# A change to a kernel

A Trainium2 kernel in raw Bass. Each change is traced through the code before it is run; then its result is given, and at the end why.

## The inputs

From the reference program:

~~~python
D_MODEL = 1024
BATCH = 1
SEQ = 256
DEPTH = 2
ATTN_HEADS = 8
ATTN_HEAD_DIM = 64
ATTN_V_DIM = 2 * ATTN_HEAD_DIM
ATTN_WIDTH = ATTN_HEADS * ATTN_V_DIM
Q_BLOCK = 128
NUM_BUCKETS = 32
MAX_DISTANCE = 128
SSM_INNER = 2 * D_MODEL
SSM_HEAD_DIM = 64
SSM_HEADS = SSM_INNER // SSM_HEAD_DIM
SSM_GROUPS = 4
SSM_STATE = 128
SSM_CONV = 5
SSM_CHUNK = 128
SSM_CONV_CH = SSM_INNER + 2 * SSM_GROUPS * SSM_STATE
MOE_GROUPS = 4
MOE_EXPERTS_PER_GROUP = 8
MOE_EXPERTS = MOE_GROUPS * MOE_EXPERTS_PER_GROUP
MOE_TOPK = 2
MOE_FF = 512
MOE_BLOCK = 128
Q_COLS = ATTN_HEADS * 2 * ATTN_HEAD_DIM
K_COLS = ATTN_HEADS * 2 * ATTN_HEAD_DIM
V_COLS = ATTN_WIDTH
Z_COLS = SSM_INNER
XBC_COLS = SSM_CONV_CH
DT_COLS = 2 * SSM_HEADS
GATE_COLS = D_MODEL
SPLITS = list(np.cumsum([Q_COLS, K_COLS, V_COLS, Z_COLS, XBC_COLS, DT_COLS, GATE_COLS]))
IN_COLS = Q_COLS + K_COLS + V_COLS + Z_COLS + XBC_COLS + DT_COLS + 2 * GATE_COLS
RMS_EPS = 1e-6
_drawn_inputs = setup_inputs
def setup_inputs(seed: int = 0) -> dict:
    key = jax.random.key(seed)
    ks = jax.random.split(key, 26)
    f32 = jnp.float32
    L = DEPTH
    def nrm(k, shape, scale):
        return jax.random.normal(k, shape, f32) * scale
    dt0 = jnp.exp(jax.random.uniform(ks[9], (L, 2, SSM_HEADS), f32, math.log(1e-3), math.log(1e-1)))
    return {
        "x": nrm(ks[0], (BATCH, SEQ, D_MODEL), 1.0),
        "norm1_g": 1.0 + nrm(ks[1], (L, D_MODEL), 0.02),
        "w_in": nrm(ks[2], (L, D_MODEL, IN_COLS), D_MODEL ** -0.5),
        "qk_norm_g": 1.0 + nrm(ks[3], (L, 2, ATTN_HEAD_DIM), 0.02),
        "lambda_qk": nrm(ks[4], (L, 4, ATTN_HEAD_DIM), 0.1),
        "attn_head_norm_g": 1.0 + nrm(ks[5], (L, ATTN_V_DIM), 0.02),
        "rel_bias": nrm(ks[6], (NUM_BUCKETS, ATTN_HEADS), 0.5),
        "conv_w": nrm(ks[7], (L, SSM_CONV, SSM_CONV_CH), SSM_CONV ** -0.5),
        "conv_b": nrm(ks[8], (L, SSM_CONV_CH), 0.02),
        "dt_bias": dt0 + jnp.log(-jnp.expm1(-dt0)),
        "a_log": jnp.log(jax.random.uniform(ks[10], (L, 2, SSM_HEADS), f32, 1.0, 16.0)),
        "d_skip": 1.0 + nrm(ks[11], (L, SSM_HEADS), 0.1),
        "ssm_norm_g": 1.0 + nrm(ks[12], (L, SSM_INNER), 0.02),
        "w_attn_out": nrm(ks[13], (L, ATTN_WIDTH, D_MODEL), ATTN_WIDTH ** -0.5),
        "w_ssm_out": nrm(ks[14], (L, SSM_INNER, D_MODEL), SSM_INNER ** -0.5),
        "w_out": nrm(ks[15], (L, D_MODEL, D_MODEL), D_MODEL ** -0.5),
        "norm2_g": 1.0 + nrm(ks[16], (L, D_MODEL), 0.02),
        "w_router_group": nrm(ks[17], (L, D_MODEL, MOE_GROUPS), D_MODEL ** -0.5),
        "b_router_group": nrm(ks[18], (L, MOE_GROUPS), 0.01),
        "w_router_expert": nrm(ks[19], (L, D_MODEL, MOE_EXPERTS), D_MODEL ** -0.5),
        "b_router_expert": nrm(ks[20], (L, MOE_EXPERTS), 0.01),
        "w_exp_gate": nrm(ks[21], (L, MOE_EXPERTS, D_MODEL, MOE_FF), D_MODEL ** -0.5),
        "w_exp_up": nrm(ks[22], (L, MOE_EXPERTS, D_MODEL, MOE_FF), D_MODEL ** -0.5),
        "w_exp_down": nrm(ks[23], (L, MOE_EXPERTS, MOE_FF, D_MODEL), MOE_FF ** -0.5),
    }
def setup_inputs(seed=0):
    import zlib
    import numpy as np
    out = dict(_drawn_inputs(seed))
    spreads = {}
    factors = {'b_router_group': 3.927}
    for name, (base, spread) in spreads.items():
        noise = np.random.default_rng([zlib.crc32(name.encode()), seed]).standard_normal(out[name].shape)
        drawn = base * np.exp(spread * noise) if base else spread * noise
        out[name] = jnp.asarray(drawn.astype(out[name].dtype))
    for name, factor in factors.items():
        out[name] = (out[name] * factor).astype(out[name].dtype)
    return out
~~~

## The kernel

This version passes the check below. Parts that the changes do not touch are left out, as marked.

~~~python
from contextlib import ExitStack
import numpy as np
import concourse.bass as bass
from concourse import mybir
F32 = mybir.dt.float32
F32R = mybir.dt.float32r
BF16 = mybir.dt.bfloat16
I32 = mybir.dt.int32
ALU = mybir.AluOpType
ACT = mybir.ActivationFunctionType
AX = mybir.AxisListType.X
P = 128
D = 1024
DEPTH = 2
TT = 2
KD = D // P
COLS = 512
HEADS, HD = 8, 64
SSM_HEADS, SSM_GROUPS, STATE = 32, 4, 128
GH = SSM_HEADS // SSM_GROUPS
INNER = 2 * D
CONV = 5
EXPERTS, GROUPS, PER_GROUP, FF = 32, 4, 8, 512
CAP = 64
# ... lines 25 to 30 stand in the diff
EPS = 1e-6
BIG = 1e30
SHARED = 5 * SSM_HEADS + GROUPS + EXPERTS + 4 * HD
SLOTS = 9
RING = 3
ORDER = (4, 5, 1, 2, 7, 8, 0, 3, 6)
BLOCKS = 28
# ... lines 38 to 42 left out
SLOT = KD * COLS
# ... lines 44 to 47 left out
XT = INNER // P
# ... lines 49 to 61 left out
    n = np.abs(rel)
    large = exact + (np.log(np.maximum(n, 1).astype(np.float32) / np.float32(exact))
                     / np.float32(np.log(128 / exact)) * np.float32(half - exact)).astype(np.int32)
    return np.where(rel > 0, half, 0) + np.where(n < exact, n, np.minimum(large, half - 1))
def bucket_onehot():
    width = 2 * TT * P
    oh = np.zeros((BUCKETS, width), np.float32)
# ... lines 69 to 74 stand in the diff
    f = [(("hT", k), 4 + k % 4) for k in range(KD)]
    for b in range(PB):
        f += [(("p", b, t), (2 * b + t) % 4) for t in range(TT)]
        if 1 <= b <= 4:
            f += [(("qkT", b - 1, t), 4 + (2 * b + t) % 4) for t in range(TT)]
        if b == 2:
            f += [(("dtT",), 6)]
# ... lines 82 to 92 left out
    for i in range(ATT + 2):
# ... lines 94 to 106 left out
        for name, _, k in feed(i):
# ... lines 108 to 125 left out
    for j in range(ALL_PAIRS):
# ... lines 127 to 134 left out
        f += [(("y2", j, n), 3 + n) for n in range(2)]
    f += [(("s", ALL_PAIRS - 1, t, n), 5 + n) for t in range(TT) for n in range(2)]
    return f
def block_use():
# ... lines 139 to 141 left out
    f += [(name, n, 1) for name in ("ws", "wa") for n in range(2) for _ in range(2 if name == "ws" else 1)]
# ... lines 143 to 145 left out
def chunk_use():
    table, used = [], 0
    for b in range(BLOCKS):
        for c in range(CHUNKS):
# ... lines 150 to 153 left out
            else:
                used += 1
                table.append(used)
    return table, used
def unit_fills():
    f = [(("xg", k), 5 + k % 3) for k in range(KD)]
    for j in range(PAIRS):
        f += [(("G", j), 7), (("g", j), 0), (("u", j), 1), (("hh", j), 2)]
        f += [(("y2", j, n), 3 + n) for n in range(2)]
# ... lines 163 to 181 left out
class Signal:
    def __init__(self, sem, mixer, unit, step=1, credit=0):
        self.sem, self.mixer, self.unit, self.step, self.credit = sem, mixer, unit, step, credit
    def at(self, ph, k):
        v = k * self.step + self.credit
        if ph.unit is not None:
            return self.sem, v + ph.unit * (self.unit * self.step)
        return self.sem, v + ph.layer * (self.mixer * self.step)
    def up(self, ph):
        ph.made[self] = ph.made.get(self, 0) + 1
        return self.sem, self.step
    def made(self, ph):
        return self.at(ph, ph.made[self])
def encoder(nc, x, columns, shared, w_router, w_dt, w_mix, rel_bias, w_exp_gate, w_exp_up, w_exp_down, out):
# ... lines 196 to 199 left out
    with ExitStack() as ctx:
        def sb(name, shape, dt=F32):
            return ctx.enter_context(nc.sbuf_tensor(name, shape, dt))
        def sig(name, mixer, unit, step=1, credit=0):
            return Signal(ctx.enter_context(nc.semaphore(name)), mixer, unit, step, credit)
        def once(name):
            return ctx.enter_context(nc.semaphore(name))
        PS = ctx.enter_context(nc.psum_tensor("PS", [P, 8, 512], F32))
        WORDS = 6 * SLOT + 4 * D + 2 * D + 3 * 2 * D + 4 * D + HEADS * 384 + 4 * D + 1024 + UNITS_SCAN * P + 8 * TT * EXPERTS + 8 * P
# ... lines 209 to 225 left out
        slot_at = [region(SLOT) for _ in range(6)]
# ... lines 227 to 232 left out
        slot8 = [view(a, KD, COLS) for a in slot_at]
        slot4 = [view(a, FF // P, D) for a in slot_at]
        low8 = [view(a, KD, COLS, dt=F32R) for a in slot_at[:RING]]
        hTl = view(slot_at[3], KD, TT * P, dt=F32R)
        high = view(slot_at[3] + 2048, HIGHS, COLS, dt=F32R)
        Z = view(slot_at[4], TT, INNER)
        BCT = view(slot_at[5], BC, TT * P)
        Btok = view(slot_at[5] + 2048, TT, SSM_GROUPS * STATE)
        qkn = view(slot_at[5] + 3072, TT, COLS)
        ybuf = view(slot_at[5] + 3072, 2, COLS)
# ... lines 243 to 252 left out
        S = view(r_q, TT, PER_GROUP * CAP, dt=F32R)
        XNl = view(r_xn, TT, D, dt=F32R)
        Sg = view(r_q + 1024, TT, PER_GROUP * CAP)
        yeh, yel = (view(r_v + i * 2 * COLS, 2, COLS, dt=F32R) for i in range(2))
# ... lines 257 to 259 left out
        xgT = view(r_x, KD, PER_GROUP * CAP)
# ... lines 261 to 270 left out
        sga, sgm = ([view(r + o, TT, COLS) for r in (r_g, r_w)] for o in (0, 1024))
        junk = view(r_v, 2 * D)
        r_cbt, r_rt = region(UNITS_SCAN * P), region(8 * TT * EXPERTS)
# ... lines 274 to 277 left out
        r_lm = [region(4 * P) for _ in range(2)]
        Lms = [view(r, 4 * P) for r in r_lm]
        dtwh, dtwl = (view(r, KD, 2 * SSM_HEADS, dt=F32R) for r in r_lm)
        lgs = Lms[0][0:GROUPS + EXPERTS, 0:TT * P]
        assert top[0] == WORDS
        stb = sb("stb", [P, COLS])
        dts = stb[0:2 * SSM_HEADS, 0:TT * P]
        silug, hh = Lms
        hhT = stb.rearrange("p (k t) -> p k t", t=P)
        dtw = sb("dtw", [P, KD, 2 * SSM_HEADS])
        wr = sb("wr", [P, KD, GROUPS + EXPERTS])
# ... lines 289 to 295 left out
        iota64 = sb("iota64", [P, CAP])
        dec = sb("dec", [P, EXPERTS])
        maskh = sb("maskh", [P, TT, EXPERTS], BF16)
# ... lines 299 to 309 left out
        o_lq = o_rb + GROUPS + EXPERTS
# ... lines 311 to 318 left out
        parts = Mt[:, 256:448].bitcast(BF16).rearrange("p (c d s h) -> p c d s h", c=TT, d=2, s=3)
        tmp = [Mt[:, i * 128:(i + 1) * 128].rearrange("p (a b) -> p a b", b=64) for i in range(8)]
        rt = view(r_rt, 8 * TT * EXPERTS).rearrange("p (a t e) -> p a t e", t=TT, e=EXPERTS)
        Xd = view(r_rt, COLS)
# ... lines 323 to 326 left out
        r1 = sb("r1", [P, 12, TT])
        rk = sb("rk", [P, TT, EXPERTS])
        gw = sb("gw", [P, TT, EXPERTS])
        sb_logit = sb("logit", [P, TT, GROUPS + EXPERTS])
        flag = sb("flag", [P, 1], I32)
        gcol = sb("gcol", [P, 1])
        cmax = sb("cmax", [P, 1])
# ... lines 334 to 340 stand in the diff
        over_drained = list(zip(*(in_layers(f"over_drained{b}", 0, UNIT_FILLS[b], credit=1) for b in range(8))))
        over_loaded = list(zip(*(in_layers(f"over_loaded{s}", 0, PAIRS, step=16) for s in range(6))))
        over_step = in_layers("over_step", 0, 2)
        over_S = in_layers("over_S", 0, 1)
        over_Sg = in_layers("over_Sg", 0, 1)
        over_yeh = in_layers("over_yeh", 0, 2 * PAIRS)
        high_ready = sig("high_ready", BLOCKS * CHUNKS, 0)
# ... lines 348 to 353 left out
        small_in = sig("small_in", 2, 0, step=16)
        columns_in = sig("columns_in", 1, 0, step=16)
# ... lines 356 to 365 left out
        dtw_in = sig("dtw_in", 1, 0, step=16)
# ... lines 367 to 389 left out
        yeh_ready = sig("yeh_ready", 2 * ALL_PAIRS, 0)
        bt_in = sig("bt_in", 1, 0, step=16)
# ... lines 392 to 406 left out
        def fill(ph, *key):
            bank, n = ph.plan(key)
            sem_ = fills(ph)[bank].up(ph)
            assert ph.made[fills(ph)[bank]] == n, key
            return sem_
        def full(ph, *key):
            bank, n = ph.plan(key)
            return fills(ph)[bank].at(ph, n)
# ... lines 415 to 417 left out
        def free(ph, *key):
            bank, n = ph.plan(key)
            return drains(ph)[bank].at(ph, n - 1)
        def drain(ph, *key):
            bank, _ = ph.plan(key)
            return drains(ph)[bank].up(ph)
        def out_of(ph, *key):
            bank, n = ph.plan(key)
            return drains(ph)[bank].at(ph, n)
        def expert_block(j, kind, e):
            n = 6 * j + 2 * kind + e
# ... lines 429 to 435 stand in the diff
            eng.sem_inc(s_anchor, 1)
        def bank(ph, *key):
            return PS[:, ph.plan(key)[0], :]
        def weights(of, chunk):
            b, c = divmod(chunk, CHUNKS)
            if XB <= b < FB:
                return of[b % RING][:, 4 * (c % 2):4 * (c % 2) + 4, (c // 2) * P:(c // 2 + 1) * P]
# ... lines 443 to 449 left out
        def ds(i, n):
            return bass.ds(i, n) if not isinstance(i, int) else slice(i, i + n)
        def check_made(ph, signals):
            for name, s in signals.items():
                want = s.mixer if ph.unit is None else s.unit
                assert ph.made.get(s, 0) == want, (name, ph.made.get(s, 0), want)
        block = ctx.enter_context(nc.Block())
        @block.sync
        def _(sp):
            sp.dma_start(X, x.rearrange("b (t p) d -> p (b t) d", p=P)).then_inc(s_x, 16)
            sp.dma_start(rel[:, :], rel_bias).then_inc(s_rel, 16)
            sp.dma_start(oh.rearrange("p a b -> p (a b)"), onehot_dram).then_inc(s_rel, 16)
            def channel_vectors(l, ph):
                sp.dma_start(vcols[l][:, :], columns[ds(l, 1)].rearrange("a p c -> p (a c)")
                             ).then_inc(*columns_in.up(ph))
            def vectors(l, ph):
                def lr(a):
                    return a[ds(l, 1)]
                for dst, src in (
                    (bc[:, :], lr(shared).to_broadcast([P, SHARED])),
                    (wr[:, :, :].rearrange("p k c -> p (k c)"), lr(w_router).rearrange("a p c -> p (a c)")),
                ):
                    sp.dma_start(dst, src).then_inc(*small_in.up(ph))
                sp.dma_start(dtw[:, :, :].rearrange("p k c -> p (k c)"), lr(w_dt).rearrange("a p c -> p (a c)")
                             ).then_inc(*dtw_in.up(ph))
            def layer(l, last):
                ph = Phase(l)
                def lr(a):
                    return a[ds(l, 1)]
                blocks = [w_mix[ds(l * BLOCKS + b, 1)].rearrange("a p f -> p (a f)") for b in range(BLOCKS)]
                def load(j, kind, e):
                    n, slot = expert_block(j, kind, e)
                    src = (w_exp_gate, w_exp_up, w_exp_down)[kind][ds(l * EXPERTS + 2 * j + e, 1)]
# ... lines 483 to 488 stand in the diff
                for i, src in enumerate(blocks):
                    if i < RING:
                        sp.wait_ge(*filled[0 if i else 1].at(ph, 0))
                    else:
                        sp.wait_ge(*full(ph, *BLOCK_USE[i - RING]))
                    sp.dma_start(slot8[i % RING].rearrange("p k c -> p (k c)"), src).then_inc(*loaded[i % RING].up(ph))
                    if l == 0 and i == RING - 1:
                        vectors(0, ph)
                    if i == RING + 1:
                        sp.wait_ge(*filled[4].at(ph, 0))
                        sp.wait_ge(s_skew, 16)
                        sp.dma_start(BT, bass.AP(table_dram.tensor, 0, [[1, P], [WIN, HEADS], [1, 384]])
                                     ).then_inc(*bt_in.up(ph))
                    if i == FB + 7:
                        sp.wait_ge(*full(ph, "mT", XT - 1))
                        load(0, 0, 0)
                    if i == FB + 11:
                        sp.wait_ge(*full(ph, "ws", 1, 1))
                        load(0, 0, 1)
                        load(0, 2, 0)
                sp.wait_ge(*full(ph, "wa", 1, 1))
                load(0, 1, 0)
                sp.wait_ge(*full(ph, "wo", 0, 1))
                load(0, 1, 1)
                sp.wait_ge(*full(ph, "wo", 1, 1))
                load(0, 2, 1)
                load(1, 0, 0)
# ... lines 516 to 522 stand in the diff
                        sp.wait_ge(*flag_ready.at(ph, 1))
                        sp.sem_inc(s_anchor, 1)
                        over = sp.value_load(flag[0:1, 0:1], min_val=0, max_val=1)
# ... lines 526 to 531 stand in the diff
                    with sp.Fori(1, PASSES) as b:
                        with sp.Fori(0, GROUPS) as g:
                            unit(Phase(l, (b - 1) * GROUPS + g, g))
                    all_passed(sp, over_drained[l], Phase(l, UNITS - 1))
            def expert(ph, j, s):
                return ds(ph.layer * EXPERTS + ph.group * PER_GROUP + (2 * j + s), 1)
            def gate(ph, j, s):
                sp.dma_start(slot8[4 + s].rearrange("p k f -> p (k f)"), w_exp_gate[expert(ph, j, s)].rearrange("a p f -> p (a f)")
                             ).then_inc(*over_loaded[ph.layer][4 + s].up(ph))
            def up(ph, j, s):
                sp.dma_start(slot8[s].rearrange("p k f -> p (k f)"), w_exp_up[expert(ph, j, s)].rearrange("a p f -> p (a f)")
                             ).then_inc(*over_loaded[ph.layer][s].up(ph))
            def down(ph, j, s):
                sp.dma_start(slot4[2 + s].rearrange("p k f -> p (k f)"), w_exp_down[expert(ph, j, s)].rearrange("a p f -> p (a f)")
                             ).then_inc(*over_loaded[ph.layer][2 + s].up(ph))
            def pair(ph, j):
                for s in range(2):
                    sp.wait_ge(*before(ph, "g", j))
                    gate(ph, j, s)
                for s in range(2):
                    sp.wait_ge(*before(ph, "u", j))
                    up(ph, j, s)
                for s in range(2):
                    sp.wait_ge(*before(ph, "y2", j, 1))
                    down(ph, j, s)
# ... lines 557 to 563 left out
            for t in range(TT):
                for n in range(2):
                    cols = slice(n * COLS, (n + 1) * COLS)
                    sp.wait_ge(*out_of(Phase(DEPTH - 1), "s", ALL_PAIRS - 1, t, n))
                    sp.dma_start(rows[:, t, cols], X[:, t, cols]).then_inc(s_out, 16)
            sp.wait_ge(s_out, 16 * 2 * TT)
        @block.tensor
        def _(pe):
# ... lines 572 to 580 left out
            def keep_busy(count):
                for _ in range(count):
                    pe.matmul(PS[:, 3, :], identb[:, :], maskb[:, 0:1, :].to_broadcast([P, 4, P]),
                              start=True, stop=True, skip_group_check=True)
            def transpose2(ph, src, key):
                pe.wait_ge(*free(ph, *key))
                for t in range(TT):
                    ins = pe.transpose(bank(ph, *key)[:, t * P:(t + 1) * P], src(t), ident[:, :])
                ins.then_inc(*fill(ph, *key))
            def part_product(ph, keys, chunk, k, last, xh, xl):
                if k == 0:
                    for key in keys:
                        pe.wait_ge(*free(ph, *key))
                pe.wait_ge(*low_ready.at(ph, chunk + 1))
                for t, key in enumerate(keys):
                    ts = slice(t * P, (t + 1) * P)
# ... lines 597 to 600 left out
                    if k == last:
                        ins.then_inc(*fill(ph, *key))
                if k < last:
                    ins.then_inc(*chunk_used.up(ph))
            def product(ph, keys, first, blocks, xh, xl, ahead=None, behind=None):
                last = blocks * CHUNKS - 1
                for k in range(blocks * CHUNKS):
                    if ahead:
                        ahead(k)
                    part_product(ph, keys, first * CHUNKS + k, k, last, xh, xl)
                    if behind:
                        behind(k)
            def layer(l):
# ... lines 614 to 620 left out
                def qk_transpose(b):
                    for t in range(TT):
                        pe.wait_ge(*out_of(ph, "p", b, t))
                        pe.wait_ge(*free(ph, "qkT", b, t))
# ... lines 625 to 627 left out
                        ins.then_inc(*fill(ph, "qkT", b, t))
                for b in range(PB):
# ... lines 630 to 633 left out
                    if b == 2:
                        pe.wait_ge(*dtwl_ready.at(ph, 1))
                        pe.wait_ge(*free(ph, "dtT"))
# ... lines 637 to 641 left out
                        ins.then_inc(*fill(ph, "dtT"))
                    if b == 3:
                        pe.wait_ge(*out_of(ph, "dtT"))
                        pe.wait_ge(*free(ph, "dt"))
# ... lines 646 to 648 left out
                        ins.then_inc(*fill(ph, "dt"))
                    if b == 5:
                        pe.wait_ge(*a_ready.at(ph, 1))
                        pe.wait_ge(*free(ph, "ac"))
# ... lines 653 to 658 left out
                        ins.then_inc(*fill(ph, "ac"))
                    if b == 7:
                        pe.wait_ge(*parts_ready.at(ph, 1))
                        pe.wait_ge(*free(ph, "cum"))
                        for c in range(TT):
                            for d in range(2):
                                n = (2 * c + d) * P
                                ins = pe.matmul(PS[0:3 * SSM_HEADS, 6, n:n + P],
                                                parts[:, c, d].rearrange("p s h -> p (s h)"), identb[:, :],
                                                start=True, stop=True)
                        ins.then_inc(*fill(ph, "cum"))
                for c in range(CT + 3):
                    if c < CT:
                        pe.wait_ge(*free(ph, "x", c))
                        o = bank(ph, "x", c)[:, 0:TT * P]
                        for half in range(2):
# ... lines 675 to 682 left out
                            ins.then_inc(*(fill(ph, "x", c) if half else chunk_used.up(ph)))
                    e = c - 3
                    if 0 <= e < XT + SSM_GROUPS:
                        src = us[:, e % 3, :] if e < XT else BCT[:, e - XT, :]
                        pe.wait_ge(*u_ready.at(ph, e + 1))
                        pe.wait_ge(*free(ph, "xT", e))
                        for t in range(TT):
                            ins = pe.transpose(bank(ph, "xT", e)[:, t * P:(t + 1) * P], src[:, t * P:(t + 1) * P],
                                               ident[:, :])
                        ins.then_inc(*fill(ph, "xT", e))
# ... lines 693 to 696 left out
                def decay_sums(i):
                    j, q = i // 2, i % 2
                    c, g = j // SSM_GROUPS, j % SSM_GROUPS
                    pe.wait_ge(*free(ph, "D", j, q))
# ... lines 701 to 712 left out
                    ins.then_inc(*fill(ph, "D", j, q))
                def scores(i):
                    h, qt = i // 2, i % 2
                    pe.wait_ge(*free(ph, "sc", i))
                    if i == 0:
                        pe.wait_ge(*out_of(ph, "xT", XT))
                    for m in range(2):
                        rows = slice(m * HD, (m + 1) * HD)
                        ins = pe.matmul(PS[:, 6 + m, 0:TT * P], qT[rows, h, qt * P:(qt + 1) * P], kT[rows, h, :],
                                        start=True, stop=True)
                    ins.then_inc(*fill(ph, "sc", i))
# ... lines 724 to 734 left out
                for i in range(ATT + 2):
                    j, q = i // 2, i % 2
                    c, g = j // SSM_GROUPS, j % SSM_GROUPS
                    cs = slice(c * P, (c + 1) * P)
                    if i >= 2:
# ... lines 740 to 742 left out
                        pe.wait_ge(*free(ph, "o", e))
# ... lines 744 to 746 left out
                        ins.then_inc(*fill(ph, "o", e))
                    if i < ATT:
# ... lines 749 to 751 left out
                        if i < TT:
                            pe.wait_ge(*free(ph, "cb", i))
# ... lines 754 to 757 left out
                            ins.then_inc(*fill(ph, "cb", i))
                    if q and i < ATT:
                        pe.wait_ge(*out_of(ph, "st", j))
                        pe.wait_ge(*free(ph, "off", j))
                        pe.matmul(bank(ph, "off", j), BCT[:, SSM_GROUPS + g, cs], stb[:, :],
                                  start=True, stop=True).then_inc(*fill(ph, "off", j))
                    if q == 0 and 1 <= j <= UNITS_SCAN:
                        e = j - 1
                        pe.wait_ge(*M_ready.at(ph, 2 * j))
                        pe.wait_ge(*free(ph, "y", e))
# ... lines 768 to 771 left out
                        ins.then_inc(*fill(ph, "y", e))
                    if i == ATT:
                        next_gate(0)
                    if 0 <= i - 1 < ATT:
                        e = i - 1
                        pe.wait_ge(*at_ready.at(ph, e + 1))
                        pe.wait_ge(*free(ph, "aT", e))
# ... lines 779 to 781 left out
                        ins.then_inc(*fill(ph, "aT", e))
# ... lines 783 to 785 left out
                    if q == 0 and i < ATT:
                        pe.wait_ge(*xd_ready.at(ph, j + 1))
                        pe.wait_ge(*free(ph, "st", j))
                        pe.matmul(bank(ph, "st", j), Btok[:, 1 - c, g * P:(g + 1) * P], Xd[:, :],
                                  start=True, stop=True).then_inc(*fill(ph, "st", j))
# ... lines 791 to 807 left out
                def merged_transposes(first):
                    for k in range(first, first + KD // 2):
# ... lines 810 to 825 left out
                def logits(k):
                    if k == 0:
                        pe.wait_ge(*free(ph, "lgT"))
# ... lines 829 to 842 left out
                ins.then_inc(*fill(ph, "lgT"))
                pe.wait_ge(*out_of(ph, "lgT"))
                pe.wait_ge(*free(ph, "lg"))
# ... lines 846 to 848 left out
                ins.then_inc(*fill(ph, "lg"))
                keep_busy(20)
                pe.wait_ge(*mask_ready.at(ph, 1))
                pe.wait_ge(*free(ph, "rank"))
# ... lines 853 to 857 left out
                pe.matmul(PS[:, 1, 64:96], onesb[:, :], msk[:, 1, :], start=False, stop=True
                          ).then_inc(*fill(ph, "rank"))
# ... lines 860 to 870 left out
            def scatter(ph, j, t):
                for n in range(2):
                    pe.wait_ge(*out_of(ph, "y2", j, n))
                    pe.wait_ge(*out_of(ph, "G", j))
                    pe.wait_ge(*free(ph, "s", j, t, n))
                    o, pick_t = bank(ph, "s", j, t, n), Gm[:, t * P:(t + 1) * P]
                    pe.matmul(o, pick_t, yeh[:, n, :], start=True, stop=False)
                    pe.matmul(o, pick_t, yel[:, n, :], start=False, stop=True
                              ).then_inc(*fill(ph, "s", j, t, n))
            def first_pass(ph):
                def gather(h, i):
# ... lines 882 to 884 left out
                    pe.wait_ge(*free(ph, *key))
                    for k in (2 * i, 2 * i + 1):
                        for t in range(TT):
                            for part in (XNh, XNl):
                                ins = pe.matmul(bank(ph, *key)[:, (k % 2) * HALF:(k % 2 + 1) * HALF],
                                                part[:, t, k * P:(k + 1) * P], S2[h % 2][:, t, :],
                                                start=(t == 0 and part is XNh), stop=(t == TT - 1 and part is XNl))
                    ins.then_inc(*fill(ph, *key))
                def first_gather(i, t, part):
                    for k in (2 * i, 2 * i + 1):
                        ins = pe.matmul(bank(ph, "xg", 0, i)[:, (k % 2) * HALF:(k % 2 + 1) * HALF],
                                        part[:, t, k * P:(k + 1) * P], S2[0][:, t, :],
                                        start=(part is XNh and t == 0 and k % 2 == 0),
                                        stop=(part is XNl and t == TT - 1), skip_group_check=True)
# ... lines 899 to 901 left out
                for i in range(4):
                    pe.wait_ge(*free(ph, "xg", 0, i))
                    for t in range(TT):
                        first_gather(i, t, XNh)
                pe.wait_ge(*xnl_ready.at(ph, 1))
                for i in range(4):
                    first_gather(i, 0, XNl)
                pe.wait_ge(*xnl_ready.at(ph, 2))
                for i in range(4):
                    first_gather(i, 1, XNl).then_inc(*fill(ph, "xg", 0, i))
# ... lines 912 to 928 stand in the diff
                    for i in gathered(j):
                        gather(h + 1, i)
                    pe.wait_ge(*out_of(ph, "u", j))
                    pe.wait_ge(*free(ph, "hh", j))
                    for k in range(FF // P):
                        ins = pe.transpose(PS[:, 2, k * P:(k + 1) * P], hh[:, k * P:(k + 1) * P], ident[:, :])
                    ins.then_inc(*fill(ph, "hh", j))
# ... lines 936 to 939 left out
                    pe.wait_ge(*free(ph, "G", j))
                    for t in range(TT):
                        pe.transpose(PS[:, 7, t * P:(t + 1) * P], S2[h % 2][:, t, at:at + P].bitcast(F32), ident[:, :])
                    for t in range(TT):
                        ins = pe.matmul(PS[:, 7, TT * P:TT * P + 2], S2[h % 2][:, t, at:at + P].bitcast(F32),
                                        gw[:, t, 2 * j:2 * j + 2],
# ... lines 946 to 961 stand in the diff
                        over = pe.value_load(flag[0:1, 0:1], min_val=0, max_val=1)
                for t in range(TT):
                    scatter(ph, ALL_PAIRS - 1, t)
                return over
            def unit(ph):
                pe.wait_ge(*over_S[ph.layer].at(ph, 1))
                for k in range(KD):
                    pe.wait_ge(*free(ph, "xg", k))
                    for t in range(TT):
                        for part in (XNh, XNl):
                            ins = pe.matmul(bank(ph, "xg", k), part[:, t, k * P:(k + 1) * P], S[:, t, :],
                                            start=(t == 0 and part is XNh), stop=(t == TT - 1 and part is XNl))
                    ins.then_inc(*fill(ph, "xg", k))
# ... lines 975 to 977 left out
                for j in range(PAIRS):
                    for name, first in (("g", 4), ("u", 0)):
                        pe.wait_ge(*over_loaded[ph.layer][first].at(ph, j + 1))
                        pe.wait_ge(*over_loaded[ph.layer][first + 1].at(ph, j + 1))
                        pe.wait_ge(*free(ph, name, j))
                        for k in range(KD):
                            for s in range(2):
                                ins = pe.matmul(bank(ph, name, j)[s * CAP:(s + 1) * CAP, :],
                                                xgT[:, k, (2 * j + s) * CAP:(2 * j + s + 1) * CAP],
                                                slot8[first + s][:, k, :], start=(k == 0), stop=(k == KD - 1))
                        ins.then_inc(*fill(ph, name, j))
# ... lines 989 to 991 left out
                    pe.wait_ge(*free(ph, "hh", j))
                    for k in range(FF // P):
                        ins = pe.transpose(PS[:, 2, k * P:(k + 1) * P], hh[:, k * P:(k + 1) * P], ident[:, :])
                    ins.then_inc(*fill(ph, "hh", j))
                    if j:
                        scatter(ph, j - 1, 1)
                    pe.wait_ge(*free(ph, "G", j))
# ... lines 999 to 1003 left out
                    ins.then_inc(*fill(ph, "G", j))
# ... lines 1005 to 1007 left out
                    for n in range(2):
                        pe.wait_ge(*free(ph, "y2", j, n))
                        for k in range(FF // P):
                            for s in range(2):
                                ins = pe.matmul(PS[s * CAP:(s + 1) * CAP, 3 + n, :],
                                                hhT[:, k, s * CAP:(s + 1) * CAP],
                                                slot4[2 + s][:, k, n * COLS:(n + 1) * COLS],
                                                start=(k == 0), stop=(k == FF // P - 1))
                        ins.then_inc(*fill(ph, "y2", j, n))
# ... lines 1017 to 1022 left out
        def _(act):
# ... lines 1024 to 1027 left out
            def cast(ph, first, count):
                for chunk in range(first, first + count):
                    b, c = divmod(chunk, CHUNKS)
                    if c == 0:
                        act.wait_ge(*loaded[b % RING].at(ph, b // RING + 1))
                    if chunk >= HIGHS:
                        act.wait_ge(*chunk_free(ph, chunk))
                    nc.scalar.activation(highs(chunk), weights(slot8, chunk), ACT.Copy).then_inc(*high_ready.up(ph))
# ... lines 1036 to 1039 left out
            def layer(l):
# ... lines 1041 to 1044 left out
                for t in range(TT):
                    if l:
                        for n in range(2):
                            act.wait_ge(*out_of(Phase(l - 1), "s", ALL_PAIRS - 1, t, n))
# ... lines 1049 to 1067 left out
                for b in range(PB):
# ... lines 1069 to 1078 left out
                    for t in range(TT):
                        act.wait_ge(*full(ph, "p", b, t))
                        if b < 4:
                            if b:
                                act.wait_ge(*rs_in.at(ph, 1 + b))
                            nc.scalar.activation(sq[:, t * COLS:(t + 1) * COLS], bank(ph, "p", b, t), ACT.Square
                                                 ).then_inc(*sumsq.up(ph))
                        elif b == 4:
                            nc.scalar.activation(V[:, t, 0:COLS], bank(ph, "p", b, t), ACT.Copy
                                                 ).then_inc(*drain(ph, "p", b, t))
                        else:
                            nc.scalar.activation(Z[:, t, (b - 5) * COLS:(b - 4) * COLS], bank(ph, "p", b, t),
# ... lines 1091 to 1141 left out
                for i in range(ATT + 2):
# ... lines 1143 to 1150 left out
                    if i < ATT:
# ... lines 1152 to 1156 left out
                        for d, to in enumerate((Lms[i % 2], PS[:, 5, :])):
                            for n in range(4):
                                hc = d * SSM_HEADS + g * GH + q * 4 + n
                                ns = slice(n * P, (n + 1) * P)
                                ins = nc.scalar.activation(to[:, ns], PS[:, 4 + d, ns], ACT.Exp,
# ... lines 1162 to 1181 left out
                    for name, b, k in (() if i else tuple(feed(-1))) + tuple(feed(i)):
                        cast(ph, b * CHUNKS + k + HIGHS, 1)
                        if k == CHUNKS - 1:
                            for t in range(TT):
                                dst = {"v1": V[:, t, COLS:], "ga": sga[0][:, t, :], "gm": sgm[0][:, t, :]}[name]
# ... lines 1187 to 1207 left out
                def sigmoid(name, to):
                    for t in range(TT):
                        act.wait_ge(*full(ph, name, 1, t))
                        nc.scalar.activation(to[:, t, :], bank(ph, name, 1, t), ACT.Sigmoid
# ... lines 1212 to 1280 left out
            def gate(ph, j):
                act.wait_ge(*full(ph, "g", j))
                act.wait_ge(*free(ph, "u", j))
                nc.scalar.activation(silug, PS[:, 0, :], ACT.Silu).then_inc(*drain(ph, "g", j))
            def rest(ph, j):
                yeh_done = yeh_ready if ph.unit is None else over_yeh[ph.layer]
                act.wait_ge(*full(ph, "hh", j))
                act.wait_ge(*before(ph, "y2", j, 1))
# ... lines 1289 to 1291 left out
                act.wait_ge(*free(ph, "y2", j, 1))
# ... lines 1293 to 1301 left out
                for n in range(2):
                    act.wait_ge(*full(ph, "y2", j, n))
# ... lines 1304 to 1315 left out
        def _(dve):
# ... lines 1317 to 1339 left out
            def layer(l):
# ... lines 1341 to 1344 left out
                def rsqrt(n, count, width, done=None):
                    var, half, y, a, r = (st[:, o:o + n] for o in (0, 16, 32, 48, 64))
                    v.tensor_scalar(var, var, 1.0 / width, EPS, ALU.mult, ALU.add).then_inc(*rs_in.up(ph))
# ... lines 1348 to 1645 left out
                v.tensor_scalar(flag[:, :], cmax[:, :], float(CAP), None, ALU.is_gt).then_inc(*flag_ready.up(ph))
# ... lines 1647 to 1693 left out
            def scaled_low(ph, j):
                yeh_done = yeh_ready if ph.unit is None else over_yeh[ph.layer]
                dve.wait_ge(*out_of(ph, "G", j))
                for n in range(2):
                    dve.wait_ge(*full(ph, "y2", j, n))
                    dve.wait_ge(*yeh_done.at(ph, 2 * j + n + 1))
                    v.scalar_tensor_tensor(out=yel[:, n, :], in0=PS[:, 3 + n, :], scalar=gcol[:, 0:1],
                                           in1=yeh[:, n, :], op0=ALU.mult, op1=ALU.subtract
                                           ).then_inc(*drain(ph, "y2", j, n))
# ... lines 1703 to 1735 left out
        def _(pool):
# ... lines 1737 to 1835 left out
def blocked(w):
    n, rows, cols = w.shape
    b = w.reshape(n, rows // D, KD, P, cols // COLS, COLS).transpose(0, 4, 1, 3, 2, 5)
    return b.reshape(n, -1, P, KD * COLS)
def laid_out(inputs):
# ... lines 1841 to 1856 left out
    parts = [main[:, 0:5], main[:, 6:10], main[:, 10:16], main[:, 5:6], ga[:, 0:1], gm[:, 0:1], ga[:, 1:], gm[:, 1:],
# ... lines 1858 to 1882 left out
~~~

## The check

Each version is built for the chip and then run in the instruction-level simulator with its race detector on. The run must end, and the outputs must be finite and agree with the reference within bounds. A version can fail by a data race, a semaphore race, a deadlock, NaN or inf, wrong values, a read of memory that it has not written, or a refusal by the build. The simulator fills memory that was never written with NaN and refuses most reads of bytes that still belong to an earlier tile. The race detector takes semaphore waits and drains, with what follows from them, as order. Queue order serves between TensorE's matmuls and transposes, except in the row-tile case below; on another engine it does not order a compute instruction's write after an earlier compute instruction's read, whatever the distance. It also counts as data races, when nothing orders them, two engines on one PSUM bank and 32-partition quadrant, reads included; two matmuls from different row tiles of one tiling mode into one bank and quadrant; and two Pool instructions in which different Q7 cores both read or both write the same 16 partitions, the cores being counted from each operand's start partition. A wait on an engine's compute instruction covers its earlier compute instructions. Most reads of SBUF or PSUM bytes last written under another tensor's name are refused, padding included.

## Change 1, to the kernel above

~~~diff
--- before.py
+++ after.py
@@ -25,6 +25,7 @@
 PAIRS = PER_GROUP // 2
 ALL_PAIRS = EXPERTS // 2
 HALF = 4 * 64
+QUARTERS = 4
 HALVES = EXPERTS // 4
 PASSES = TT * P // CAP
 BUCKETS = 32
@@ -69,6 +70,10 @@
     for j in range(width - 1):
         oh[int(bucket(np.array(TT * P - 1 - j))), j] = 1.0
     return oh
+def parts_of(n):
+    if n >= 6 * ALL_PAIRS - 4:
+        return 0
+    return {SLOTS: 4, SLOTS + 1: 4, SLOTS + 2: 2, SLOTS + 3: 2}.get(n, 1)
 def gathered(j):
     return (2 * (j % 2), 2 * (j % 2) + 1) if j // 2 + 1 < HALVES else ()
 def mixer_fills():
@@ -334,7 +339,10 @@
         filled = [sig(f"filled{b}", MIX_FILLS[b], 0, credit=1) for b in range(8)]
         drained = [sig(f"drained{b}", MIX_FILLS[b], 0, credit=1) for b in range(8)]
         ring_loads = [len(range(s, BLOCKS, RING)) if s < RING else 0 for s in range(SLOTS)]
-        loaded = [sig(f"loaded{s}", ring_loads[s] + len(range(ORDER.index(s), 6 * ALL_PAIRS, SLOTS)), 0, step=16) for s in range(SLOTS)]
+        loaded = [sig(f"loaded{s}", ring_loads[s] + sum(parts_of(n) for n in range(ORDER.index(s), 6 * ALL_PAIRS, SLOTS)), 0,
+                      step=16) for s in range(SLOTS)]
+        tail_loaded = [[sig(f"tail_loaded{kind}_{i}", 2, 0, step=16) for i in range(QUARTERS)] for kind in (1, 2)]
+        quarter_used = sig("quarter_used", QUARTERS, 0)
         def in_layers(name, *how, **more):
             return [sig(f"{name}_{i}", *how, **more) for i in range(DEPTH)]
         over_filled = list(zip(*(in_layers(f"over_filled{b}", 0, UNIT_FILLS[b], credit=1) for b in range(8))))
@@ -429,7 +437,7 @@
             return n, ORDER[n % SLOTS]
         def here(ph, j, kind, e):
             n, slot = expert_block(j, kind, e)
-            return loaded[slot].at(ph, ring_loads[slot] + n // SLOTS + 1)
+            return loaded[slot].at(ph, ring_loads[slot] + sum(parts_of(m) for m in range(n % SLOTS, n + 1, SLOTS)))
         def all_passed(eng, of, ph):
             for b in range(8):
                 eng.wait_ge(*of[b].at(ph, of[b].mixer if ph.unit is None else of[b].unit))
@@ -483,6 +491,12 @@
                     to = (slot4 if kind == 2 else slot8)[slot]
                     sp.dma_start(to.rearrange("p k f -> p (k f)"), src.rearrange("a p f -> p (a f)")
                                  ).then_inc(*loaded[slot].up(ph))
+                def load_part(n, part, parts, signal=None):
+                    slot, width = ORDER[n % SLOTS], SLOT // parts
+                    cols = slice(part * width, (part + 1) * width)
+                    src = (w_exp_gate, w_exp_up, w_exp_down)[n % 6 // 2][ds(l * EXPERTS + 2 * (n // 6) + n % 2, 1)]
+                    sp.dma_start(slot8[slot].rearrange("p k f -> p (k f)")[:, cols], src.rearrange("a p f -> p (a f)")[:, cols]
+                                 ).then_inc(*(signal or loaded[slot]).up(ph))
                 def used(n):
                     j, kind = n // 6, n % 6 // 2
                     return full(ph, *(("g", j), ("u", j), ("y2", j, 1))[kind])
@@ -516,7 +530,15 @@
                 load(1, 0, 1)
                 sp.wait_ge(*full(ph, "lgT"))
                 load(1, 1, 0)
-                for n in range(SLOTS, 6 * ALL_PAIRS):
+                for part in range(4):
+                    sp.wait_ge(*(quarter_used.at(ph, part + 1) if part < 3 else full(ph, "g", 0)))
+                    for n in (SLOTS, SLOTS + 1):
+                        load_part(n, part, 4)
+                for part in range(2):
+                    sp.wait_ge(*(full(ph, "u", 0) if part else quarter_used.at(ph, 4)))
+                    for n in (SLOTS + 2, SLOTS + 3):
+                        load_part(n, part, 2)
+                for n in range(SLOTS + 4, 6 * ALL_PAIRS - 4):
                     sp.wait_ge(*used(n - SLOTS))
                     load(n // 6, n % 6 // 2, n % 2)
                     if n == 2 * SLOTS:
@@ -526,6 +548,13 @@
                         if not last:
                             channel_vectors(l + 1, Phase(l + 1))
                             vectors(l + 1, Phase(l + 1))
+                for kind in (1, 2):
+                    first = 6 * (ALL_PAIRS - 1) + 2 * kind
+                    for n in (first, first + 1):
+                        sp.wait_ge(*used(n - SLOTS))
+                    for part in range(QUARTERS):
+                        for n in (first, first + 1):
+                            load_part(n, part, QUARTERS, tail_loaded[kind - 1][part])
                 check_made(ph, {f"loaded{s}": loaded[s] for s in range(SLOTS)})
                 with sp.If(over > 0):
                     all_passed(sp, filled, ph)
@@ -912,17 +941,23 @@
                 for j in range(ALL_PAIRS):
                     h, at = j // 2, (j % 2) * 2 * CAP
                     for kind, name in enumerate(("g", "u")):
-                        pe.wait_ge(*here(ph, j, kind, 0))
-                        pe.wait_ge(*here(ph, j, kind, 1))
+                        last_up = kind == 1 and j == ALL_PAIRS - 1
+                        if not last_up:
+                            pe.wait_ge(*here(ph, j, kind, 0))
+                            pe.wait_ge(*here(ph, j, kind, 1))
                         pe.wait_ge(*free(ph, name, j))
                         for k in range(KD):
                             if kind == 0 and j % 2 == 0 and k % 2 == 0:
                                 pe.wait_ge(*out_of(ph, "xg", h, k // 2))
+                            if last_up and k % 2 == 0:
+                                pe.wait_ge(*tail_loaded[0][k // 2].at(ph, 2))
                             for e in range(2):
                                 ins = pe.matmul(bank(ph, name, j)[e * CAP:(e + 1) * CAP, :],
                                                 xgT2[h % 2][:, k, at + e * CAP:at + (e + 1) * CAP],
                                                 slot8[expert_block(j, kind, e)[1]][:, k, :],
                                                 start=(k == 0), stop=(k == KD - 1))
+                            if j == 0 and k in ((1, 3, 5) if kind == 0 else (3,)):
+                                ins.then_inc(*quarter_used.up(ph))
                         ins.then_inc(*fill(ph, name, j))
                     if j:
                         scatter(ph, j - 1, 0)
@@ -946,16 +981,27 @@
                                         start=(t == 0), stop=(t == TT - 1))
                     ins.then_inc(*fill(ph, "G", j))
                     pe.wait_ge(*out_of(ph, "hh", j))
-                    for e in range(2):
-                        pe.wait_ge(*here(ph, j, 2, e))
-                    for n in range(2):
-                        pe.wait_ge(*free(ph, "y2", j, n))
+                    def down(n, k):
+                        for e in range(2):
+                            ins = pe.matmul(PS[e * CAP:(e + 1) * CAP, 3 + n, :], hhT[:, k, e * CAP:(e + 1) * CAP],
+                                            slot4[expert_block(j, 2, e)[1]][:, k, n * COLS:(n + 1) * COLS],
+                                            start=(k == 0), stop=(k == FF // P - 1))
+                        if k == FF // P - 1:
+                            ins.then_inc(*fill(ph, "y2", j, n))
+                    if j < ALL_PAIRS - 1:
+                        for e in range(2):
+                            pe.wait_ge(*here(ph, j, 2, e))
+                        for n in range(2):
+                            pe.wait_ge(*free(ph, "y2", j, n))
+                            for k in range(FF // P):
+                                down(n, k)
+                    else:
+                        for n in range(2):
+                            pe.wait_ge(*free(ph, "y2", j, n))
                         for k in range(FF // P):
-                            for e in range(2):
-                                ins = pe.matmul(PS[e * CAP:(e + 1) * CAP, 3 + n, :], hhT[:, k, e * CAP:(e + 1) * CAP],
-                                                slot4[expert_block(j, 2, e)[1]][:, k, n * COLS:(n + 1) * COLS],
-                                                start=(k == 0), stop=(k == FF // P - 1))
-                        ins.then_inc(*fill(ph, "y2", j, n))
+                            pe.wait_ge(*tail_loaded[1][k].at(ph, 2))
+                            for n in range(2):
+                                down(n, k)
                     if j == ALL_PAIRS // 2:
                         pe.wait_ge(*flag_ready.at(ph, 1))
                         pe.sem_inc(s_anchor, 1)
~~~

### Trace

1. The diff, hunk by hunk.
 - `QUARTERS = 4`, plus a new module function `parts_of(n)`: how many DMAs feed `loaded` for load n.
 - Totals of `loaded[s]` become sums of `parts_of`. New semaphores: 8 in `tail_loaded` (unit count 2, step 16), and `quarter_used` (4 per layer).
 - `here` uses the same sums.
 - `load_part` is added on SP. It writes a column range of `slot8[slot]`.
 - Loads 9 to 12 are split, with finer waits. The ordinary loop now runs over n = 13..91.
 - Loads 92 to 95 go in quarters to `tail_loaded`.
 - TensorE: waits for the last "u" move into the k loop, and `quarter_used` is raised at pair 0.
 - TensorE: the last pair's down product becomes k-outer, n-inner, on banks 3 and 4.

2. Slot map. With `ORDER = (4, 5, 1, 2, 7, 8, 0, 3, 6)`:
 - n=0,1 (g, pair 0) are in slots 4,5; n=2,3 (u, pair 0) in slots 1,2.
 - n=9 (9%6=3, up of expert 3) reuses slot 4. n=10 (down) uses slot 5, n=11 (down) slot 1, n=12 (g, pair 2) slot 2.
 - n=92,93 (up, pair 15) are in slots 1,2, and n=94,95 (down, pair 15) in 7,8.

3. Is a quarter overwritten before TensorE has read it? `load_part(n, part, 4)` writes words part*1024 to part*1024+1023. `slot8` is [8, 512], so that is k = 2*part and 2*part+1.
 - TensorE raises `quarter_used` on the e=1 matmul at k=1, 3 and 5 of g, giving 1, 2, 3. Part 0 waits 1, part 1 waits 2, part 2 waits 3, and part 3 waits `full(ph, "g", 0)`.
 - The Trainium skill's tensor engine page states that matmuls start and complete in program order, so the increment covers the e=0 matmul and lower k. Both slots 4 and 5 are safe.

4. The same for halves in slots 1 and 2. Width 2048 words is k=0..3. `(3,)` raises the fourth increment after k=3 of u. Part 0 waits `quarter_used.at(ph, 4)`, part 1 waits `full(ph, "u", 0)`. The halves match. No matmul carries two increments, since the fill is at k=7. Layer 1 adds 4 to each target, and layer 0 makes exactly 3+1=4.

5. Do the increments on `loaded` agree with the totals?
 - Slot 4 holds n=0, 9, 18, ..., 90: 11 loads, n=9 counting 4, total 14. SP makes 1 + 4 + 9 = 14.
 - Slot 5: n=1, 10, ..., 91: also 14.
 - Slot 1 holds n=2, 11, ..., 83, 92: 1+2+8+0 = 11 plus 9 ring loads. SP makes the same, and n=92 goes to `tail_loaded`.
 - Slot 2 likewise with 12 and 93. Slot 7 (n=4..85, then 94) loses one on both sides, and so does slot 8.
 `check_made` therefore holds.

6. Can `here` pass early, with several DMAs in flight on one semaphore? The skill's DMA page warns that engine completions of a later DMA can fill an earlier one's count. For n=9 the wait is 1+4=5 steps, 80, reached only when all four parts have their full 16. The next increment of `loaded[4]` is n=18, issued after `used(9)`, the fill of u for pair 1, which is later than the TensorE wait. No wait names an intermediate count. The part increments also start after `quarter_used`, hence after the TensorE wait on the n=0 target. The ring casts' waits on `loaded[1]` and `loaded[2]` belong to products long finished by then.

7. Tail semaphores. `tail_loaded[kind - 1][part]` receives 16 from each of two experts. TensorE waits `.at(ph, 2)`: 32 in layer 0, 64 in layer 1. Each is the complete sum. Layer 1's increments follow TensorE waits of layer 0 through `filled`. `signal or loaded[slot]` takes the signal, as `Signal` defines no truth value or length.

8. Are slots free for the tail? For kind 1: `used(83)` is y2 of pair 13, `used(84)` is g of pair 14. For kind 2: `used(85)` is g of pair 14, `used(86)` is u of pair 14. Each is the former user of slots 1, 2, 7, 8. None depends on loads 92 to 95, so SP cannot block TensorE in a cycle. Loads 90,91 are issued in the ordinary loop, so `here(ph, 15, 0, e)` is met.

9. Quarter to operand in the tail. For u, quarter k//2 holds k and k+1, and the wait stands at even k: k=0,2,4,6 wait parts 0..3. For down, `slot4` is [4, 1024], so quarter k is exactly row k, both n halves included, and `tail_loaded[1][k]` is waited before both. The flat copy through `slot8` for a down matrix is the same 4096 words, as in `slot4`'s flat form. `slot8[7]` and `slot8[8]` must exist already: n=13 (gate) and n=14 (up) use them. The lines that add their addresses to `slot_at` are left out, but the old code wrote and read both forms of these slots.

10. Reordered down product. Are two accumulation groups disturbed? n chooses bank 3 or 4; e chooses partitions 0-63 or 64-127, separate quadrants. `start` at k=0 clears only one bank and the quadrants written, per the skill's PSUM page, so interleaving n is harmless. All operands span 128 contraction partitions, so no row-tile clash arises. The fill for n=0 comes at k=3, after the last bank 3 write; ScalarE then reads bank 3 while TensorE writes bank 4.

11. Does waiting both frees first create a cycle? `free(ph, "y2", 15, 1)` needs the drain of y2(14,1), by `scaled_low(14)`. The earlier `scatter(14, ...)` already waits `out_of(ph, "y2", 14, n)`, so both are met. Fill order per bank is unchanged, so the assertion in `fill` holds.

12. Handover to layer 1. SP block 0 waits bank 1's total, which includes u(15); blocks 1 and 2 follow in SP's order, so slots 1 and 2 are not overwritten early. In the overflow branch SP waits all `filled`; the y2(15) fills follow every tail wait, so the tail DMAs have landed.

13. Build matters. `parts_of` uses module constants defined before any call. Column slices are 4 KiB or 8 KiB contiguous runs on 128 partitions. SBUF does not grow. Nine more semaphores are taken; the printed declarations are only a part, and the remaining ones are in left-out lines. `flag` handling at n == 18 still lies inside 13..91.

14. Weighing. No fault was found. The riskiest new access is the early overwrite of slots 4 and 5 while g of pair 0 still runs; `ins.then_inc(*quarter_used.up(ph))` at k=1, 3, 5 against `quarter_used.at(ph, part + 1)` closes it. What remains is the unseen semaphore count and the partial DMAs sharing one semaphore. The forecast is a pass.

Verdict before the run: it passes the check (chance of passing: 90 in 100).

### Result

The version read memory that it had not written, or went out of bounds.

~~~text
RuntimeError: Attempt to read data for sbuf tensor view16_64 (id: 22) accessed memory that's potentially conflicting with
  - view7_55 (line 225, 
~~~

## Trying a fix

The message refuses a read through `view16_64` (id 22) because its bytes conflict with `view7_55`; line 225 belongs to the latter, and the text is cut there. `load_part` always writes `slot8[slot]`, but down matrices are read through `slot4[...]` in `down`. `slot8` and `slot4` are separate views over each address in `slot_at`. The numbers differ by nine, likely one list of nine slots apart. In the split loads, n=10 and n=11 give 10 % 6 // 2 = 11 % 6 // 2 = 2, so both are down matrices, in slots 5 and 1; the tail adds 94 and 95. Step 9 took equal words for enough. The repair must write under the name that is read, as `load` does. Choosing the view inside `load_part` mends all four loads and leaves the readers alone.

~~~diff
--- before.py
+++ after.py
@@ -496,5 +496,6 @@
                     cols = slice(part * width, (part + 1) * width)
                     src = (w_exp_gate, w_exp_up, w_exp_down)[n % 6 // 2][ds(l * EXPERTS + 2 * (n // 6) + n % 2, 1)]
-                    sp.dma_start(slot8[slot].rearrange("p k f -> p (k f)")[:, cols], src.rearrange("a p f -> p (a f)")[:, cols]
+                    to = (slot4 if n % 6 // 2 == 2 else slot8)[slot]
+                    sp.dma_start(to.rearrange("p k f -> p (k f)")[:, cols], src.rearrange("a p f -> p (a f)")[:, cols]
                                  ).then_inc(*(signal or loaded[slot]).up(ph))
                 def used(n):
~~~

Down parts are now written and read under `slot4`, gate and up parts under `slot8`; both flatten to 4096 words, so columns, counts and semaphores stay the same. The new risk is slots 5 and 1: parts enter under `slot4` while TensorE still reads later rows under `slot8`. Those rows are disjoint bytes, which a check by bytes accepts. A fault later in the run could still have been hidden. A pass is likely. Chance of passing: 87 in 100.

The patched version passed the check.

The passing run confirms that writing the down parts through `slot4` removes the refusal, and that no second fault was hidden behind it in the simulator; it was not run on a chip. The patch changes only the name under which the down parts are written: the addresses, the bytes and the waits are the same, so it quiets the check and does not change what a chip would do. It gives up neither an overlap nor a split load. "One list of nine slots apart" rests on left-out lines: `SLOTS` is 9, but the printed `slot_at` line makes only six regions, so the printed code does not settle the numbering of the views. No other printed place needs mending.

## Why change 1 failed

The deciding rule is in the check's text: "Most reads of SBUF or PSUM bytes last written under another tensor's name are refused, padding included." Before the change, `load` met it with `to = (slot4 if kind == 2 else slot8)[slot]`, so each matrix was written under the name that its reader uses.

The Trainium skill's SBUF page says an operand is a start address with steps and counts, so a chip should not be harmed (not run).

On a chip. Only the checker objects to this; by the code and the pages no harm to the result on a chip follows (not run).

The trace in hindsight. Step 9 went wrong: "The flat copy through `slot8` for a down matrix is the same 4096 words, as in `slot4`'s flat form." The word arithmetic is right, but it was taken to settle legality. The check's sentence about another tensor's name was not applied, and the step closed instead on the old code having used both forms of a slot. The choice of view in the printed old `load`, beside the new `slot8[slot]`, was the clue.

Step 2 had already labelled n=10 and n=11 as down loads but did not ask under which name they were written. Step 13 listed build matters and passed over the name as well. Step 14 called the early overwrite of slots 4 and 5 the riskiest access; the destination view in `load_part` was riskier.

Step 1 also mislabels `tail_loaded`: `sig(..., 2, 0, step=16)` gives a mixer count of 2 and a unit count of 0. This slip has no part in the failure, and step 7 uses the count correctly. Recounted, the slot map, the `loaded` totals and the quarter thresholds of steps 2 to 5 stand.

To carry over. When a new load helper replaces one that chose between two aliased views by matrix kind, check for each load it serves that the view written is the view the reader uses, as well as that the bytes agree.
